# A change to a kernel

A Trainium2 kernel in raw Bass. Each change is traced through the code before it is run; then its result is given, and at the end why.

## The inputs

From the reference program:

~~~python
D_MODEL = 1024
BATCH = 1
SEQ = 512
DEPTH = 2
DEC_BATCH = 8
DEC_SEQ = 8
PAST_LEN = 4096
PAGE_SIZE = 128
N_MIXERS = 2
N_HGRN_LAYERS = (DEPTH + 1) // 2
N_S5_LAYERS = DEPTH // 2
HGRN_HEAD_DIM = 128
HGRN_HEADS = D_MODEL // HGRN_HEAD_DIM
HGRN_CHUNK = 32
S5_GROUP_CH = 16
S5_GROUPS = D_MODEL // S5_GROUP_CH
S5_STATE = 64
S5_DT_MIN = 1e-3
S5_DT_MAX = 1e-1
D_FF = 2816
MACARON_SCALE = 0.5
EPS = 1e-6
GATE_FLOOR = 1e-30
kernel_name = "hgrn2_s5_macaron_hybrid_step"
_drawn_inputs = setup_inputs
def setup_inputs(seed: int = 0) -> dict:
    key = jax.random.key(seed)
    ks = iter(jax.random.split(key, 32))
    f32 = jnp.float32
    def nrm(shape, scale):
        return jax.random.normal(next(ks), shape, f32) * scale
    def gain(shape):
        return 1.0 + nrm(shape, 0.02)
    D, F = D_MODEL, D_FF
    G, GC, P = S5_GROUPS, S5_GROUP_CH, S5_STATE
    H, K = HGRN_HEADS, HGRN_HEAD_DIM
    NA, NB = N_HGRN_LAYERS, N_S5_LAYERS
    return {
        "x_prompt": nrm((BATCH, SEQ, D), 1.0),
        "x_sample": nrm((DEC_BATCH, DEC_SEQ, D), 1.0),
        "state_hgrn": nrm((NA, DEC_BATCH, H, K, K), 0.3),
        "state_s5_re": nrm((NB, DEC_BATCH, G, P), 0.1),
        "state_s5_im": nrm((NB, DEC_BATCH, G, P), 0.1),
        "ln_ffn1": gain((DEPTH, D)),
        "ffn1_w_in": nrm((DEPTH, D, 2 * F), D ** -0.5),
        "ffn1_w_out": nrm((DEPTH, F, D), F ** -0.5),
        "ln_mix": gain((DEPTH, D)),
        "ln_ffn2": gain((DEPTH, D)),
        "ffn2_w_in": nrm((DEPTH, D, 2 * F), D ** -0.5),
        "ffn2_w_out": nrm((DEPTH, F, D), F ** -0.5),
        "hgrn_lb_logits": nrm((DEPTH, D), 0.1),
        "hgrn_w_in": nrm((NA, D, 4 * D), D ** -0.5),
        "hgrn_gnorm": gain((NA, K)),
        "hgrn_w_out": nrm((NA, D, D), D ** -0.5),
        "s5_a_re": -0.5 + nrm((NB, G, P), 0.01),
        "s5_a_im": jnp.pi * jnp.arange(P, dtype=f32) + nrm((NB, G, P), 0.01),
        "s5_log_dt": jax.random.uniform(next(ks), (NB, G), f32, math.log(S5_DT_MIN), math.log(S5_DT_MAX)),
        "s5_b_re": nrm((NB, G, P, GC), (2 * GC) ** -0.5),
        "s5_b_im": nrm((NB, G, P, GC), (2 * GC) ** -0.5),
        "s5_c_re": nrm((NB, G, GC, P), (2 * P) ** -0.5),
        "s5_c_im": nrm((NB, G, GC, P), (2 * P) ** -0.5),
        "s5_d": nrm((NB, D), 1.0),
        "s5_w_glu": nrm((NB, D, 2 * D), D ** -0.5),
        "ln_final": gain((D,)),
    }
def setup_inputs(seed=0):
    import zlib
    import numpy as np
    out = dict(_drawn_inputs(seed))
    spreads = {}
    factors = {'ln_ffn1': 3.681,
     'ln_ffn2': 5.747,
     'hgrn_gnorm': 15.982,
     's5_a_re': 16.727,
     's5_c_re': 24.504,
     's5_c_im': 24.648,
     'ln_final': 7.822}
    for name, (base, spread) in spreads.items():
        noise = np.random.default_rng([zlib.crc32(name.encode()), seed]).standard_normal(out[name].shape)
        drawn = base * np.exp(spread * noise) if base else spread * noise
        out[name] = __import__('jax').numpy.asarray(drawn.astype(out[name].dtype))
    for name, factor in factors.items():
        out[name] = (out[name] * factor).astype(out[name].dtype)
    return out
~~~

## The kernel

This version passes the check below. Parts that the changes do not touch are left out, as marked.

~~~python
from contextlib import ExitStack
import concourse.bass as bass
from concourse import mybir
F32 = mybir.dt.float32
F32R = mybir.dt.float32r
I32 = mybir.dt.int32
U8 = mybir.dt.uint8
ALU = mybir.AluOpType
ACT = mybir.ActivationFunctionType
D_MODEL = 1024
SEQ = 512
DEC_BATCH = 8
# ... lines 13 to 29 left out
FAST_GROUPS = (6, 8, 8)
FAST = ("ffn2_0", "ffn1_1", "ffn2_1")
LATE = 2
UNITS = sum(FAST_GROUPS)
KP = 4
# ... lines 35 to 59 left out
def phases():
    at = {"pair": 0, "tile": 0}
    out = []
    def ffn(name):
        f0 = 0
        for g, n in enumerate(FAST_GROUPS if name in FAST else F_GROUPS):
            if name in FAST:
                up = Phase("sup", (name, g), 0, NK, 2, at)
                up.units, up.v0 = n, FAST.index(name) * UNITS + f0
# ... lines 69 to 82 left out
class Chain:
    def __init__(self, eng, sem):
        self.eng, self.sem, self.base, self.n = eng, sem, 0, 0
    def __call__(self, ins):
        self.n += 1
        ins.then_inc(self.sem, 1)
        self.eng.wait_ge(self.sem, self.base + self.n)
    def begin(self, ins):
        self.n += 1
        ins.then_inc(self.sem, 1)
        return self.base + self.n
    def settle(self):
        done, self.base, self.n = self.n, self.base + self.n, 0
        return done
def build_trunk(nc, x_prompt, x_sample, state_hgrn, state_s5_re, state_s5_im, ln_ffn1, ffn1_w_in, ffn1_w_out,
# ... lines 98 to 100 left out
    PH, END = phases()
# ... lines 102 to 240 left out
    for b in range(2):
        at3 = [w_at + 4 * UNIT * n + HALF_BUF for n in PIECES_AT[b]]
        s_raw.append([sb(f"s_raw{b}{g}", [P, 2, KP, P], at=a) for g, a in enumerate(at3)])
        s_lo.append([sb(f"s_lo{b}{g}", [P, 2, KP, P], F32R, at=a) for g, a in enumerate(at3)])
    fg_hi = sb("fg_hi", [P, NK, T], F32R, at=overlay)
    fg_lo = sb("fg_lo", [P, NK, T], F32R, at=overlay + 4 * NK * T)
    form_size = 4 * KP * FORMS * HALF
    hf_hi = sb("hf_hi", [P, KP, FORMS, HALF], F32R, at=h_at)
    fast_at = overlay + 2 * 4 * NK * T
    hf_lo = sb("hf_lo", [P, KP, FORMS, HALF], F32R, at=fast_at)
    fast_at += form_size
    s_raw6 = [sb(f"s_raw6{b}", [P, KP, P], at=fast_at + 4 * KP * P * b) for b in range(3)]
    s_lo6 = [sb(f"s_lo6{b}", [P, KP, P], F32R, at=fast_at + 4 * KP * P * b) for b in range(3)]
    fast_at += 3 * 4 * KP * P
    s_hi = sb("s_hi", [P, FORMS, KP, P], F32R, at=fast_at)
    fast_at += 4 * FORMS * KP * P
# ... lines 257 to 271 left out
    ps = nc.alloc_psum_tensor("ps", [P, 8, BANK], F32)
# ... lines 273 to 280 left out
    with ctx:
# ... lines 282 to 314 left out
        g_full = sem("g_full")
# ... lines 316 to 400 left out
        s_lo_done = sem("s_lo_done")
        prod_done = sem("prod_done")
        snap_done = sem("snap_done")
# ... lines 404 to 410 left out
        form_ready = sem("form_ready")
# ... lines 412 to 431 left out
        V_LATE = LATE * UNITS
# ... lines 433 to 453 left out
        POOLED = (UNITS, UNITS + 1)
        def n_sum(v):
            return v // 2 + 1 - sum(p <= v and p % 2 == v % 2 for p in POOLED)
        N_FORM = 2 * KP + 1
# ... lines 458 to 472 left out
        def follows(v):
            return v + 1 if (v + 1) % UNITS else None
# ... lines 475 to 500 left out
        def _(sp):
# ... lines 502 to 529 left out
            def load_pair(ph, i):
                for j in range(2):
# ... lines 532 to 541 left out
                    else:
                        for r in range(2):
                            k0, k1 = r * ph.kt // 2, (r + 1) * ph.kt // 2
                            sp.dma_start(dst[:, 0, k0:k1], src[0][:, k0:k1]).then_inc(w_dma[j], 16)
            def load_unit(v):
                q, f = divmod(v, UNITS)
# ... lines 548 to 622 left out
            for ph in PH:
# ... lines 624 to 690 left out
                elif ph.fast:
                    load_pair(ph, 0)
                    n_up = ph.f0 + ph.kt
                    if n_up < UNITS or ph.name[0] == "ffn2_0":
                        for v in range(2):
                            load_unit(FAST.index(ph.name[0]) * UNITS + n_up + v)
# ... lines 697 to 726 left out
        def _(pool):
# ... lines 728 to 731 left out
            nc.gpsimd.affine_select(out=ident[:], in_=ident[:], compare_op=ALU.not_equal, fill=1.0, base=0,
                                    pattern=[[-1, P]], channel_multiplier=1).then_inc(consts, 1)
            nc.gpsimd.iota(m_i[0][:], pattern=[[1, P]], base=0, channel_multiplier=0).then_inc(consts, 1)
            nc.gpsimd.iota(m_i[1][:], pattern=[[0, P]], base=0, channel_multiplier=1).then_inc(consts, 1)
# ... lines 736 to 739 left out
            nc.gpsimd.affine_select(out=own_seq[:], in_=own_seq[:], compare_op=ALU.is_ge, fill=0.0, base=0,
                                    pattern=[[-DEC_SEQ, DEC_BATCH]], channel_multiplier=1).then_inc(consts, 1)
            pool.wait_ge(consts, 7)
            nc.gpsimd.affine_select(out=own_seq[:], in_=own_seq[:], compare_op=ALU.is_ge, fill=0.0, base=DEC_SEQ - 1,
# ... lines 744 to 751 left out
        def _(act):
# ... lines 753 to 760 left out
            def split(ph, j, i, prev, i_prev, k0=0):
# ... lines 762 to 773 left out
                nc.scalar.activation(w_hi[j][:, k0 * P:ph.size], w_raw[j][:, k0 * P:ph.size], ACT.Copy)\
# ... lines 775 to 823 left out
            def form_tile(r, m, taken):
# ... lines 825 to 844 left out
                elif p < KP - 1:
# ... lines 846 to 852 left out
            def sup(n, ph):
                base, down_ph, was = up_at[ph.name], PH[n + 1], PH[n - 1]
                def gate_high(vl):
                    act.wait_ge(g_full, base + vl + 1)
                    nc.scalar.activation(cols(fg_hi, vl), ft_g[:], ACT.Copy).then_inc(g_hi_done, 1)
                def snap(v, f):
                    out = (fau[:, 0:HALF], fe[:], fau[:, HALF:T])[f]
                    act.wait_ge(prod_done, 7 * v + f + 1)
                    if f == 0 and v % UNITS:
                        act.wait_ge(post_done, 3 * (v - 1) + 2)
                    elif f == 0:
                        act.wait_ge(form_done, 16 * (v // UNITS + 1))
                    nc.scalar.activation(out, bank_of(v, (0, 2, 0)[f]), ACT.Copy).then_inc(snap_done, 1)
                def silu(v):
                    u = base + v - ph.v0
                    act.wait_ge(post_done, 3 * v + 3)
                    act.wait_ge(g_full, u)
                    nc.scalar.activation(ft_s[:], fca[:], ACT.Silu).then_inc(silu_done, 1)
                for vl in range(ph.units):
                    v, last = ph.v0 + vl, vl == ph.units - 1
                    nxt, place = follows(v), v % UNITS
                    snap(v, 0)
                    if place == 0:
# ... lines 876 to 878 left out
                        root(FORMED[v // UNITS])
# ... lines 880 to 888 left out
                    else:
                        if vl:
                            gate_high(vl - 1)
# ... lines 892 to 903 left out
                    if last:
                        gate_high(vl)
# ... lines 906 to 975 left out
            def ffn_up(n, ph):
                base = up_at[ph.name]
                ct0 = PIECES.get((ph.kind, ph.name))
                def unit(i, j, last=False):
                    u = i * 2 + (base + j)
# ... lines 981 to 991 left out
                    act.wait_ge(g_full, u)
                    nc.scalar.activation(t_s[:], t_a[:], ACT.Silu).then_inc(silu_done, 1)
                    act.wait_ge(g_full, u + 1)
# ... lines 995 to 1038 left out
            def fast_down(n, ph):
                r = MAKES.get((ph.kind, ph.name))
                for m in range(NK):
# ... lines 1042 to 1047 left out
                    if r in FORMED:
                        if m in (3, 5):
                            unit_high(FORMED.index(r) * UNITS, m - 3)
                            unit_high(FORMED.index(r) * UNITS, m - 2)
# ... lines 1052 to 1252 left out
        def _(dve):
# ... lines 1254 to 1265 left out
            def rest(ph, j, i, k0=0):
                dve.wait_ge(w_hi_done[j], i + (ph.pair0 + 1))
                at = slice(k0 * P, ph.size)
# ... lines 1269 to 1286 left out
            def form_tile(r, m):
# ... lines 1288 to 1292 left out
                if not odd:
                    V.tensor_tensor(r_even[:, 1], r_even[:, 0], r_even[:, 2], ALU.subtract).then_inc(form_done, 1)
                    add_square(r, m)
                    if m == 2 and q != LATE:
                        sum_fourth(q * UNITS)
# ... lines 1298 to 1302 left out
                V.tensor_tensor(r_odd[:, 3], r_odd[:, 1], r_even[:, 2], ALU.subtract).then_inc(form_done, 1)
                dve.wait_ge(form_done, 16 * q + 4 * p + 2)
                V.scalar_tensor_tensor(out=r_odd[:, 4], in0=r_odd[:, 2], scalar=-1.0, in1=r_odd[:, 0], op0=ALU.mult,
                                       op1=ALU.subtract).then_inc(form_done, 1)
                if p < KP - 1:
                    add_square(r, m)
                    if q != LATE and m == 1:
                        sum_three(q * UNITS)
                    elif q != LATE:
                        unit_rest(q * UNITS, p - 1)
                    form_rest(q, p, 2, 7, 2 * p + 2)
                else:
                    form_rest(q, p, 2, 5, 2 * p + 2)
                    add_square(r, m)
                    form_rest(q, p, 5, 7, 2 * p + 3)
            def sum_three(v):
                if v in POOLED:
                    dve.wait_ge(pool_sums[v % 2], 32)
                else:
                    dve.wait_ge(a_ld[v % 2], 32 * (v // 2 + 1))
                    dve.wait_ge(d_ld[v % 3], 16 * (v // 3 + 1))
                    V.tensor_tensor(raw_of(v, 1), raw_of(v, 1), raw_of(v, 6), ALU.add).then_inc(sum1_done[v % 2], 1)
                    dve.wait_ge(b_ld[v % 2], 32 * (v // 2 + 1))
                    V.tensor_tensor(raw_of(v, 4), raw_of(v, 4), raw_of(v, 0), ALU.add).then_inc(sum3_done[v % 2], 1)
                    dve.wait_ge(sum1_done[v % 2], n_sum(v))
                if v >= 2:
                    dve.wait_ge(prod_done, 7 * (v - 2) + 3)
                V.tensor_tensor(raw_of(v, 2), raw_of(v, 1), raw_of(v, 0), ALU.add).then_inc(sums_done, 1)
            def sum_fourth(v):
                dve.wait_ge(b_ld[v % 2], 32 * (v // 2 + 1))
                dve.wait_ge(sums_done, 2 * v + 1)
                if v >= 2:
                    dve.wait_ge(prod_done, 7 * (v - 2) + 6)
                V.tensor_tensor(raw_of(v, 5), raw_of(v, 2), raw_of(v, 3), ALU.add).then_inc(sums_done, 1)
            def unit_rest(v, g):
                if g == 0 and v not in POOLED:
                    dve.wait_ge(sum3_done[v % 2], n_sum(v))
                if g < 2:
                    dve.wait_ge(sums_done, 2 * v + g + 1)
                dve.wait_ge(s_hi_done, 4 * v + g + 1)
                V.tensor_tensor(lo_group(v, g), raw_group(v, g), f32(hi_group(g)), ALU.subtract).then_inc(s_lo_done, 1)
            def sup(n, ph):
                base, down_ph = up_at[ph.name], PH[n + 1]
                def gate(vl):
                    v, u = ph.v0 + vl, base + vl
                    dve.wait_ge(silu_done, u + 1)
                    dve.wait_ge(g_hi_done, u)
                    dve.wait_ge(prod_done, 7 * v + 7)
                    V.tensor_tensor(ft_g[:, 0:HALF], bank_of(v, 0), ft_s[:, 0:HALF], ALU.mult)
                    V.tensor_tensor(ft_g[:, HALF:T], fc22[:], ft_s[:, HALF:T], ALU.mult).then_inc(g_full, 1)
                def gate_rest(vl):
                    dve.wait_ge(g_hi_done, base + vl + 1)
                    V.tensor_tensor(cols(fg_lo, vl), ft_g[:], f32(cols(fg_hi, vl)), ALU.subtract).then_inc(g_ready, 1)
                def lower_sum(v):
                    dve.wait_ge(prod_done, 7 * v + 5)
                    dve.wait_ge(snap_done, 3 * v + 2)
                    V.tensor_tensor(fc22[:], bank_of(v, 0), fe[:], ALU.add).then_inc(post_done, 1)
                def upper_sum(v):
                    dve.wait_ge(prod_done, 7 * v + 6)
                    dve.wait_ge(snap_done, 3 * v + 3)
                    V.tensor_tensor(halves(fca[:]), upper_sums(v), halves(fau[:]), ALU.add).then_inc(post_done, 1)
                def normalised(v):
                    dve.wait_ge(post_done, 3 * v + 2)
                    V.tensor_tensor(fca[:], fca[:], rstd[:], ALU.mult).then_inc(post_done, 1)
                def first_unit(v):
                    sum_three(v + 1)
                    unit_rest(v + 1, 0)
                    sum_fourth(v + 1)
                    lower_sum(v)
                    unit_rest(v + 1, 1)
                    upper_sum(v)
                    reciprocal(FORMED[v // UNITS])
                    normalised(v)
                    unit_rest(v + 1, 2)
                    unit_rest(v + 1, 3)
                for vl in range(ph.units):
                    v, last = ph.v0 + vl, vl == ph.units - 1
                    nxt = follows(v)
                    if v % UNITS == 0:
                        first_unit(v)
# ... lines 1383 to 1396 stand in the diff
                    if v % UNITS != 1:
                        lower_sum(v)
                    if last:
                        rest(down_ph, 0, 0)
                    upper_sum(v)
                    normalised(v)
                    if last:
                        gate(vl)
                        gate_rest(vl)
                        rest(down_ph, 1, 0)
                    if nxt is not None:
                        unit_rest(nxt, 2)
                        unit_rest(nxt, 3)
            def tables(m):
                if m == 0:
                    link(V.memset(band[:], 0.0))
                    V.memset(band[:, P - GROUP_CH:P], 1.0).then_inc(band_done, 1)
                    V.memset(tab_r[:, :, 0:1], 0.0)
                    rotation_start()
                    rotation_double(1)
                elif m == 1:
                    rotation_double(2)
                    rotation_double(4)
                elif m == 2:
                    rotation_double(8)
                elif m == 3:
                    rotation_length()
                elif m == 4:
                    rotation_double(16)
                elif m == 5:
                    rotation_double(32, (0,))
            def fast_down(n, ph):
                r = MAKES.get((ph.kind, ph.name))
                link.settle()
                if not ph.fast:
                    dve.wait_ge(o_ready, HEADS)
                if r is not None:
                    clear_ssq(r)
                for m in range(NK):
                    i, j = divmod(m, 2)
                    dve.wait_ge(full[j], i + (ph.tile0 + 1))
                    if ph.fast:
                        V.tensor_tensor(pair(j), pair(j), halves(rstd[:]), ALU.mult).then_inc(down_scaled, 1)
                        dve.wait_ge(down_scaled, x_at[ph.name] + m + 1)
                    V.scalar_tensor_tensor(out=halves(cols(x, m)), in0=pair(j), scalar=-0.5 if ph.fast else 1.0,
                                           in1=halves(cols(x, m)), op0=ALU.mult, op1=ALU.add).then_inc(free[j], 1)
                    if m + 2 < NK:
                        rest(ph, j, i + 1, 0 if ph.fast or m else OUT_EARLY)
                    elif m + 2 == NK and r in FORMED:
                        unit_rest(FORMED.index(r) * UNITS, 2)
                        unit_rest(FORMED.index(r) * UNITS, 3)
                    elif m + 2 == NK and n + 1 < len(PH) and not into_sup(n):
                        rest(PH[n + 1], 0, 0)
                    if r in FORMED:
                        form_tile(r, m)
                    elif r is not None:
                        norm_tile(r, m)
                    if r == 4:
                        tables(m)
            def clear_ssq(r):
                dve.wait_ge(norm_full, r)
                V.memset(ssq[:], 0.0).then_inc(ssq_zero, 1)
                dve.wait_ge(ssq_zero, r)
            def reciprocal(r):
                dve.wait_ge(sd_done, r + 1)
                if r:
                    V.reciprocal(rstd[:], sq[:]).then_inc(rstd_done, 1)
                    dve.wait_ge(rstd_done, r)
            def scaled(dst, s):
                return V.tensor_tensor(halves(dst), pair(s), halves(rstd[:]), ALU.mult)
            def take_tokens(m):
                b = 4 + 2 * (m % 2)
                dve.wait_ge(x_full, m + 1)
                V.tensor_copy(x[:, m, 0:SEQ], ps[:, b, :])
                V.tensor_copy(x[:, m, SEQ:T], ps[:, b + 1, 0:SAMPLE]).then_inc(x_read, 1)
            def first_rest(a, high, low):
                at = slice(a * UNIT // 2, (a + 1) * UNIT // 2)
                dve.wait_ge(high, 1)
                V.tensor_tensor(w_lo[0][:, at], w_raw[0][:, at], f32(w_hi[0][:, at]), ALU.subtract).then_inc(low, 1)
            take_tokens(0)
# ... lines 1477 to 1705 left out
            def ffn_up(n, ph):
                base = up_at[ph.name]
# ... lines 1708 to 1710 left out
                def unit(i, j, last=False):
                    u = i * 2 + (base + j)
# ... lines 1713 to 1726 left out
                    V.tensor_tensor(t_g[:], t_b[:], t_s[:], ALU.mult).then_inc(g_full, 1)
# ... lines 1728 to 1754 left out
                at, per = link.base, PIECE_LINKS if ct0 is not None else 0
# ... lines 1756 to 1761 left out
                if first < ph.pairs - 1:
                    with dve.Fori(first, ph.pairs - 1) as i:
                        link.base = i * per + at
# ... lines 1765 to 1768 left out
                link.base = at + (ph.pairs - 1) * per
# ... lines 1770 to 1773 left out
            def down(n, ph):
# ... lines 1775 to 1791 left out
                at, per = link.base, PIECE_LINKS if pieces else 0
# ... lines 1793 to 1800 left out
                with dve.Fori(1, ph.pairs - 1) as i:
                    link.base = i * per + at
# ... lines 1803 to 1806 left out
                link.base = (ph.pairs - 1) * per + at
# ... lines 1808 to 1811 left out
                link.base = at + ph.pairs * per
            def hgrn(n_ph, ph):
# ... lines 1814 to 1983 left out
                at = link.base
                one = 1 + CHUNKS - 1
                with dve.Fori(0, HEADS // 2 - 2) as i:
                    link.base = i * (2 * one) + at
# ... lines 1988 to 1991 left out
                link.base = at + (HEADS // 2 - 2) * 2 * one
# ... lines 1993 to 2114 left out
        def _(pe):
# ... lines 2116 to 2131 left out
            def product(ph, j, a, i, hi, lo, before=None, part=None):
                k0, k1 = part or (0, ph.kt)
# ... lines 2134 to 2136 left out
                if k0 == 0:
# ... lines 2138 to 2143 left out
                for k in range(k0, k1):
# ... lines 2145 to 2151 left out
                if k1 == ph.kt:
# ... lines 2153 to 2180 left out
            tokens(NK // 2)
            for m in range(NK):
                if m > 1:
                    first_steps(0, m)
                first_steps(1, m)
                if 0 < m < NK // 2:
                    tokens(NK // 2 + m)
            pe.wait_ge(x_read, NK)
            def broadcast_rows():
                pe.wait_ge(lam_ld, 48)
                pe.wait_ge(dt_done, 1)
                turn(ps[:, 5, P:P + 3 * ST], lam_in[0:3 * ST, :], 3 * ST).then_inc(vec_full, 1)
                pe.wait_ge(diag_done, 1)
                for c in range(CHUNKS):
                    M.matmul(ps[:, 4, c * P:(c + 1) * P], ones[:], rs_diag[:, c, :], start=True, stop=True)
                M.matmul(ps[:, 5, 0:SAMPLE], ones[0:SAMPLE, :], rs_diag[0:SAMPLE, CHUNKS, 0:SAMPLE],
                         start=True, stop=True).then_inc(norm_full, 1)
            def reads_norm(ph):
                r = READS[(ph.kind, ph.name)]
                fill = NORMS[r][1]
                def before(k):
                    pe.wait_ge(h_ready, fill * NK + k + 1)
                    if k == NK - 1:
                        sum_tokens(r)
                return before
            def ffn_up(ph):
                first = reads_norm(ph) if (ph.kind, ph.name) in READS else None
                ct0 = PIECES.get((ph.kind, ph.name))
                def pair_of(i, j0=0, first=None, piece=ct0 is not None):
                    if piece:
                        c_turned(i + ct0)
                    for j in range(j0, 2):
                        for a in range(2):
                            if j0 and a == 0:
                                product(ph, j, a, i, h_hi, h_lo, None, (0, BROADCAST))
                                broadcast_rows()
                                product(ph, j, a, i, h_hi, h_lo, None, (BROADCAST, NK))
                            else:
                                product(ph, j, a, i, h_hi, h_lo, first if (j, a) == (0, 0) else None)
                    if piece:
                        b_turned(i + ct0)
                        taps(i + ct0)
                pair_of(0, int(ph is PH[0]), first)
                if ct0 is None:
                    with pe.Fori(1, ph.pairs) as i:
                        pair_of(i)
                else:
                    with pe.Fori(1, ph.pairs - 1) as i:
                        pair_of(i)
                    pair_of(ph.pairs - 1, piece=False)
            def sup(ph):
                base = up_at[ph.name]
                def block_product(v, f, k0, k1):
                    q, form = v // UNITS, FORM_OF[f]
                    out = bank_of(v, (0, 2, 0, 1, 0, 2, 0)[f])
                    for k in range(k0, k1):
                        if v % UNITS == 0:
                            count = 2 * k + (1 if form < 2 else 2 if k < KP - 1 or form < 5 else 3)
                            pe.wait_ge(form_ready, N_FORM * q + count)
                        hi, lo = hf_hi[:, k, form], hf_lo[:, k, form]
                        w_h, w_l = s_hi[:, f, k], lo_of(v, f)[:, k]
                        for n, (w, h) in enumerate(((w_h, hi), (w_h, lo), (w_l, hi))):
                            ins = M.matmul(out, w, h, start=f in (0, 1, 3) and k == 0 and n == 0,
                                           stop=f in (3, 5, 6) and k == KP - 1 and n == 2, skip_group_check=True)
                    if k1 == KP:
                        ins.then_inc(prod_done, 1)
                for vl in range(ph.units):
                    v, u = ph.v0 + vl, base + vl
                    pe.wait_ge(s_lo_done, 4 * v + 1)
                    if vl >= 2:
                        pe.wait_ge(g_full, u - 1)
                    else:
                        pe.wait_ge(free[vl], ph.tile0)
                    block_product(v, 0, 0, KP)
                    if vl >= 2:
                        pe.wait_ge(post_done, 3 * (v - 2) + 2)
                    block_product(v, 1, 0, KP)
                    pe.wait_ge(s_lo_done, 4 * v + 2)
                    pe.wait_ge(snap_done, 3 * v + 1)
                    if v % UNITS:
# ... lines 2261 to 2274 stand in the diff
            def c_turned(ct):
                pe.wait_ge(pin, ct * 96 + 96)
                pe.wait_ge(ct_done, ct)
                for r in range(2):
                    ins = turn(ps[:, 7, r * P:(r + 1) * P], c_in[:, r].rearrange("p d q -> p (d q)"))
                ins.then_inc(ct_full, 1)
            def b_turned(ct):
                pe.wait_ge(bpart_done, ct + 1)
                pe.wait_ge(wbst_done, ct)
                for r in range(2):
                    for st in range(ST_CT):
                        ins = turn(ps[:, 4 + r, st * P:(st + 1) * P], b_pow[:, r, st])
                ins.then_inc(bl_full, 1)
            def taps(ct):
                pe.wait_ge(cpart_done, ct + 1)
                pe.wait_ge(kz_done, ct)
                strips = [slice(2 * GROUP_CH * st, 2 * GROUP_CH * (st + 1)) for st in range(ST_CT)]
                def tap(r, st):
                    return M.matmul(ps[strips[st], 6, 0:P], b_blk[:, r, st], c_pow[:, r, st, 0:P],
                                    start=r == 0, stop=r == 1)
                for st in range(ST_CT):
                    tap(0, st)
                for st in range(ST_CT):
                    M.matmul(ps[strips[st], 6, 0:GROUP_CH], ident[:, strips[st]], skip_d, start=False, stop=False)
                for st in range(ST_CT):
                    ins = tap(1, st)
                ins.then_inc(tap_full, 1)
            def down(ph):
                ct0 = PIECES.get((ph.kind, ph.name))
                pieces = ct0 is not None
                made = up_at.get(ph.name, 0)
                def before(k):
                    if ph.kind == "hgrn_out":
                        pe.wait_ge(o_ready, k + 1)
                    elif k == 0:
                        pe.wait_ge(g_ready, made + ph.kt - 1)
                    elif k == ph.kt - 1:
                        pe.wait_ge(g_ready, made + ph.kt)
                hi, lo = (o_hi, o_lo) if ph.kind == "hgrn_out" else (fg_hi, fg_lo) if ph.fast else (g_hi, g_lo)
                def pair_of(i, first=None):
                    if pieces:
                        c_turned(i + ct0)
                    begun_at = None
                    if first is not None and ph.kind == "hgrn_out":
                        begun_at = HEADS - 2
                        product(ph, 0, 0, i, hi, lo, first, (begun_at, HEADS - 1))
                        product(ph, 1, 0, i, hi, lo, None, (begun_at, HEADS - 1))
                        product(ph, 0, 0, i, hi, lo, first, (HEADS - 1, HEADS))
                    else:
                        product(ph, 0, 0, i, hi, lo, first)
                    product(ph, 1, 0, i, hi, lo, None, (HEADS - 1, HEADS) if begun_at else None)
                    if pieces:
                        b_turned(i + ct0)
                        taps(i + ct0)
                if pieces:
                    pe.wait_ge(sd_done, 1)
                if ph.fast:
                    pe.wait_ge(post_done, 3 * (FAST.index(ph.name[0]) * UNITS + ph.f0 + ph.kt - 1) + 2)
                pair_of(0, before)
                with pe.Fori(1, ph.pairs) as i:
                    pair_of(i)
            def hgrn(ph):
                def level(b, n):
                    q, k = q_at(b, n), k_at(b, n)
                    last, side = n == LEVELS - 1, P // 2
                    for c in range(CHUNKS):
                        for key in range(1 if last else 2):
                            keys = slice(c * P + side * key, c * P + side * (key + 1))
                            at = slice(c * P + side, (c + 1) * P) if last else keys
                            ins = M.matmul(ps[side * key:side * (key + 1), 4 + n % 2, at], k[:, keys],
                                           q[:, at], start=True, stop=True)
                    if n < SAMPLE_LEVELS:
                        ins = M.matmul(ps[0:SAMPLE, 6 + n % 2, 0:SAMPLE], k[:, SEQ:T], q[:, SEQ:T],
                                       start=True, stop=True)
                    ins.then_inc(sc_full, 1)
                def levels(m, b, p):
                    if p == 0 and (not isinstance(m, int) or m):
                        pe.wait_ge(on_done, m)
                        pe.wait_ge(s_out_done, m)
                    pe.wait_ge(qk_done, m * LEVELS + (2 * p + 1))
# ... lines 2355 to 2409 left out
                def out_part(j, k0, k1):
                    return product(out_ph, j, 0, 0, o_hi, o_lo, lambda k: pe.wait_ge(o_ready, k + 1), (k0, k1))
                CLOSING = {2: ((0, 0, 5),), 3: ((0, 5, 6), (1, 0, 1)), 4: ((1, 1, 3),), 5: ((1, 3, 4),), 6: ((1, 4, 5),), 7: ()}
                def step(n, b, m, last=False):
# ... lines 2414 to 2416 left out
                    for at, cut in enumerate(cuts):
                        while n is not None and done < cut:
                            tile, k0 = divmod(done, NK)
                            k1 = min(NK, k0 + cut - done)
                            product(ph, tile // 2, tile % 2, n, h_hi, h_lo, first if tile == 0 else None, (k0, k1))
                            done += k1 - k0
                        if n is None and at < 2:
                            product(ph, 1, 1, HEADS - 1, h_hi, h_lo, None, ((0, 2), (2, NK))[at])
                        if n is None and at >= 2:
                            for j, k0, k1 in CLOSING[at]:
                                ins = out_part(j, k0, k1)
                                if (j, k1) == (0, OUT_EARLY):
# ... lines 2429 to 2459 left out
            def s5(ph):
# ... lines 2461 to 2534 left out
                def glu_part(a, k0, k1):
                    product(ph, 0, a, 0, z_hi, z_lo, lambda k: pe.wait_ge(z_ready, k + 1), (k0, k1))
# ... lines 2537 to 2565 left out
            def y_turned(c, k0, k1):
                n = P if c < CHUNKS else SAMPLE
                for k in range(k0, k1):
                    ins = turn(ps[0:n, Y_BANK[c] + k // 4, (k % 4) * P:(k % 4 + 1) * P], y_n[:, k, c * P:c * P + n])
                if k1 == NK:
# ... lines 2571 to 2611 left out
~~~

## The check

Each version is built for the chip and then run in the instruction-level simulator with its race detector on. The run must end, and the outputs must be finite and agree with the reference within bounds. A version can fail by a data race, a semaphore race, a deadlock, NaN or inf, wrong values, a read of memory that it has not written, or a refusal by the build. The simulator fills memory that was never written with NaN and refuses most reads of bytes that still belong to an earlier tile.

## Change 1, to the kernel above

~~~diff
--- before.py
+++ after.py
@@ -1383,14 +1383,15 @@
                         continue
                     if vl:
                         gate(vl - 1)
+                    if v % UNITS == 1:
+                        dve.wait_ge(g_full, base + vl)
+                        lower_sum(v)
                     if nxt is not None:
                         sum_three(nxt)
                     if vl:
                         gate_rest(vl - 1)
                     if nxt is not None:
                         unit_rest(nxt, 0)
-                    if v % UNITS == 1:
-                        lower_sum(v)
                     if nxt is not None:
                         sum_fourth(nxt)
                         unit_rest(nxt, 1)
@@ -2261,14 +2262,17 @@
                         block_product(v, 2, 0, KP)
                         block_product(v, 3, 0, KP)
                     else:
-                        for k0, k1 in ((0, KP - 1), (KP - 1, KP)):
-                            block_product(v, 2, k0, k1)
-                            block_product(v, 3, k0, k1)
+                        block_product(v, 2, 0, KP - 1)
+                        block_product(v, 3, 0, KP - 1)
+                        pe.wait_ge(s_lo_done, 4 * v + 3)
+                        block_product(v, 5, 0, KP - 1)
+                        block_product(v, 2, KP - 1, KP)
+                        block_product(v, 3, KP - 1, KP)
                         sum_tokens(FORMED[v // UNITS])
                     pe.wait_ge(s_lo_done, 4 * v + 3)
                     pe.wait_ge(snap_done, 3 * v + 3)
                     block_product(v, 4, 0, KP)
-                    block_product(v, 5, 0, KP)
+                    block_product(v, 5, 0 if v % UNITS else KP - 1, KP)
                     pe.wait_ge(s_lo_done, 4 * v + 4)
                     pe.wait_ge(post_done, 3 * v + 1)
                     block_product(v, 6, 0, KP)
~~~

### Trace

1. Hunks.
 - DVE `sup`: for `v % UNITS == 1`, `lower_sum(v)` moves ahead of `sum_three(nxt)`, `gate_rest(vl - 1)` and `unit_rest(nxt, 0)`, behind a new `dve.wait_ge(g_full, base + vl)`. It touches `fc22`, `fe`, PSUM `bank_of(v, 0)`, and `g_full`, `prod_done`, `snap_done`, `post_done`.
 - PE `sup`, first unit of each fast phase (v = 0, 22, 44): block 5, k = 0..2, now runs after blocks 2 and 3 for k = 0..2, behind a new `s_lo_done` wait. Blocks 2 and 3 then finish k = 3.
 - PE `sup`, later line: block 5 starts at `KP - 1` for those units and at 0 for the rest. It touches `bank_of(v, 2)`, `s_hi`, `lo_of(v, 5)` and the forms.

2. DVE hunk: can `lower_sum(1)` overwrite `fc22` while `gate(0)` reads it? `gate` ends with `V.tensor_tensor(ft_g[:, HALF:T], fc22[:], ...).then_inc(g_full, 1)`. For vl = 1, `gate(0)` raises `g_full` to base + 1, and the added wait is for base + 1. The read has completed, so that hazard is closed. FAST_GROUPS is (6, 8, 8) and UNITS is 22, so v = 1, 23, 45 each have vl = 1.

3. Does the move make a cycle? For v = 1, `lower_sum(1)` waits `prod_done` 12, that is, block 4 of unit 1. PE reaches it after `snap_done` 3*1+3 = 6. ACT must therefore issue snap(1, 2) without needing `sum_three(2)` first. ACT lines 880 to 888, which hold that order, are left out. This stays undecided, and nothing is charged to it.

4. PE counts: does splitting block 5 disturb `prod_done`? The increment stands under `if k1 == KP`. For v = 0 the closing order is 0, 1, 2, 3, 4, 5, 6, since the early block 5 part ends at k1 = 3 and adds none. The total stays 7 per unit, so every `7 * v + n` wait keeps its meaning.

5. Operands of the early part. With v = 0, f = 5, k = 0..2, `count` is 2k + 2 = 2, 4, 6, waited on `form_ready`. Block 0 earlier waited 2*3 + 1 = 7, so these are met. The low weights need the third `s_lo_done`, and the new `pe.wait_ge(s_lo_done, 4 * v + 3)` asks for 3. For q = 0 that comes from `unit_rest(..., 2)` at m = 6 of `fast_down`, before `first_unit`; the LATE case lies in left-out lines. The operands are covered as far as the print shows.

6. Accumulation: `start` is true only for f in (0, 1, 3), so block 5 adds to what block 1 left. The output table `(0, 2, 0, 1, 0, 2, 0)[f]` gives index 2 for f = 1 and for f = 5. Both write `bank_of(v, 2)`. The reordered k = 3 parts of blocks 2 and 3 write indices 0 and 1, so their sums are not mixed.

7. Who reads index 2 between blocks 1 and 5? ACT `snap(v, f)` uses `bank_of(v, (0, 2, 0)[f])`, so snap(v, 1) copies index 2 into `fe`. It waits only for `prod_done` 7v + 2, the end of block 1. `fe` must hold block 1 alone, because `lower_sum` adds it to index 0.

8. Which wait holds the early block 5 behind that copy? `snap_done` rises by one per snap, and the ACT loop opens each unit with `snap(v, 0)`. For v = 0, value 1 is snap(0, 0) and snap(0, 1) cannot be finished before value 2. PE passes `pe.wait_ge(snap_done, 3 * v + 1)`, value 1, then runs 9 matmuls of block 2 and 9 of block 3, then block 5. The wait `snap_done` 3v + 3 = 3, which covered the copy, still stands after `sum_tokens`, past the new early part.

9. Could another wait order it by a side path? `form_ready` up to 6 was already covered by block 0's wait for 7. `s_lo_done` 3 comes, for q = 0, from DVE work ahead of `first_unit`, and that work does not wait for snap(0, 1). `post_done` is not waited on there for vl = 0. Nothing PE waits for implies that the ACT read of index 2 finished. Eighteen matmuls of delay give time but no order. The Trainium skill's PSUM page states that a TensorE write and a ScalarE read of one bank and quadrant at once raise `PSUM_COLLISION`, and asks for a semaphore guard by bank. The engines run independent streams, so the write to index 2 is unordered against the ACT copy.

10. Remaining place: `0 if v % UNITS else KP - 1` completes block 5 exactly once for each k, so no term is doubled or lost.

11. Weighing. The unguarded pair, block 5's early matmul write against snap(v, 1)'s read of `bank_of(v, 2)`, arises already at v = 0. The possible cycle of step 3 would arise only at v = 1 and is unproved. If the copy ran late, `fe` would also hold wrong sums, but the race detector should report the unordered pair first. The forecast is a data race on PSUM.

Verdict before the run: it fails with a data race (chance of passing: 5 in 100).

### Result

The version failed with a data race.

~~~text
PsumBankConflict: PSUM bank conflict (core 0): PE WRITE(ps) and the earlier Activation READ(ps) both use PSUM bank 7, partitions 0-31, and nothing orders them: the earlier instruction is Activation instruction #464 and engine PE is only synchronized with Activation instructions through #463.
Prior Instruction I-3026 : ACT Activation wait:S[prod_done]>=2 out=[dt.float32@fe_190_set:[[288, 128], [1, 288]]] in=[dt.float32@ps_set+3584:[[4096, 128], [1, 288]], 0, 1, 0] func=ActivationFunctionType.Copy  update:S[snap_done]++1
Current Instruction I-15271 :  PE Matmult wait:S[form_ready]>=2 out=[dt.float32@ps_set+3584:[[4096, 128], [1, 288]]] in=[dt.float32r@hf_hi_176_set+864:[[8064, 128], [1, 288]], dt.float32r@s_hi_184_set+2560:[[3584, 128], [1, 128]]] start_tensor_calc=False stop_tensor_calc=False tile_size=(128, 128) tile_position=(0, 0) 
~~~

## Trying a fix

Steps 7 to 9 found it: Activation #464, waiting `prod_done` 2, is `snap(0, 1)` reading `bank_of(0, 2)`, bank 7. PE knows Activation only through #463, so early block 5, the matmul behind `form_ready` 2, needs a `snap_done` wait for `3 * v + 2` before it.

~~~diff
--- before.py
+++ after.py
@@ -2266,4 +2266,5 @@
                         block_product(v, 3, 0, KP - 1)
                         pe.wait_ge(s_lo_done, 4 * v + 3)
+                        pe.wait_ge(snap_done, 3 * v + 2)
                         block_product(v, 5, 0, KP - 1)
                         block_product(v, 2, KP - 1, KP)
~~~

The new wait puts early block 5 behind the `fe` copy. `snap(v, 1)` needs only `prod_done` `7 * v + 2`, and #464 following #463 suggests that it precedes `root`, so no cycle is expected. Value `3 * v + 3` needs block 2 complete, after this wait. The larger risk is step 3: a left-out Activation wait on `sum_three(2)` ahead of `snap(1, 2)` would deadlock the moved `lower_sum(1)`. Passing remains somewhat more likely. Chance of passing: 62 in 100.

The patched version passed the check.

The pass confirms that the wait for `3 * v + 2` orders early block 5 behind the copy, and that neither it nor the moved `lower_sum(v)` deadlocks in the simulator; the patched version was not run on a chip. The forecast's order of `snap(v, 1)` and `root` rested on left-out lines and on the numbering in the message. The patch cures the fault and keeps both hunks. It gives up only the overlap of early block 5, and of what PE issues after it, with that copy.

## Why change 1 failed

The deciding rule is in the message and on the Trainium skill's PSUM page: guard by bank × quadrant. Before the change, all of block 5 stood behind `pe.wait_ge(snap_done, 3 * v + 3)`, which covers `snap(v, 1)` too. On a chip an overlap would raise `PSUM_COLLISION` and could spoil the read. The intervening matmuls may hide it, and no chip was run.

The trace in hindsight. Step 8 decided it, with the reader and its wait named in step 7; both hold. Step 5's exact 7 is an assumption, since `FORM_OF` is not printed, but block 0 asked for at least 7, so the conclusion holds either way. Step 1's "each fast phase" is loose: each name in `FAST` has three `sup` phases, and only the first of them holds a unit with `v % UNITS == 0`. Step 11's "only at v = 1" is too narrow: the moved `lower_sum(v)` runs at v = 23 and 45 as well, as step 2 says.

Step 3 rested on left-out Activation lines. The patched version keeps the moved `lower_sum(v)` and its `g_full` wait and runs to the end, so the simulator shows no cycle there. Step 5 left the late phase to unseen lines; the patched version also keeps the early `s_lo_done` wait and the early part of block 5, so the pass covers units 0, 22 and 44. The message itself says nothing of units 22 and 44 of the failing version.

To carry over. When part of an accumulating product moves earlier on PE, find which other engine may still access that PSUM bank and quadrant from the previous stage, and check that a wait which implies that this access has finished comes before the first moved matmul, not only before the last part.
